# A change to a kernel

A Trainium2 kernel in raw Bass. Each change is traced through the code before it is run; then its result is given, and at the end why.

## The inputs

From the reference program:

~~~python
D_MODEL = 1024
BATCH = 1
SEQ = 512
DEPTH = 2
GRID_W = 64
CTX_LEN = 256
D_MIX = D_MODEL
D_FOURIER = D_MIX // 2
FOURIER_GROUPS = 8
FOURIER_GW = D_FOURIER // FOURIER_GROUPS
D_MLSTM = D_MIX - D_FOURIER
MLSTM_HEADS = 4
MLSTM_HD = D_MLSTM // MLSTM_HEADS
N_GATE = 4 * MLSTM_HEADS
D_IN = D_FOURIER + 2 * D_MLSTM + N_GATE
CONV_K = 3
CHUNK = 128
D_FF = 2816
N_MOD = 9
FFN_RES = 0.5
EPS = 1e-6
kernel_name = "hybrid_fourier_mlstm_macaron_dit"
_drawn_inputs = setup_inputs
def setup_inputs(seed: int = 0) -> dict:
    key = jax.random.key(seed)
    ks = jax.random.split(key, 20)
    nrm = lambda k, shape, s: jax.random.normal(k, shape, jnp.float32) * s
    forget_bias = jnp.linspace(3.0, 6.0, MLSTM_HEADS, dtype=jnp.float32)
    gb = nrm(ks[14], (DEPTH, 4, MLSTM_HEADS), 0.1)
    gb = gb + jnp.stack([jnp.zeros_like(forget_bias), forget_bias,
                         jnp.zeros_like(forget_bias), forget_bias])[None]
    return {
        "x": nrm(ks[0], (BATCH, SEQ, D_MODEL), 1.0),
        "c": nrm(ks[1], (BATCH, D_MODEL), 1.0),
        "ctx": nrm(ks[2], (BATCH, CTX_LEN, D_MODEL), 1.0),
        "c_ctx": nrm(ks[3], (D_MODEL,), 1.0),
        "w_ada": nrm(ks[4], (DEPTH, D_MODEL, N_MOD * D_MODEL), 0.5 * D_MODEL ** -0.5),
        "b_ada": nrm(ks[5], (DEPTH, N_MOD * D_MODEL), 0.02),
        "norm_w": 1.0 + nrm(ks[6], (DEPTH, 6, D_MODEL), 0.05),
        "w_ff_in": nrm(ks[7], (DEPTH, 2, D_MODEL, 2 * D_FF), D_MODEL ** -0.5),
        "w_ff_out": nrm(ks[8], (DEPTH, 2, D_FF, D_MODEL), D_FF ** -0.5),
        "w_in": nrm(ks[9], (DEPTH, D_MODEL, D_IN), D_MODEL ** -0.5),
        "w_fmix": nrm(ks[10], (DEPTH, FOURIER_GROUPS, FOURIER_GW, FOURIER_GW), FOURIER_GW ** -0.5),
        "conv_w": nrm(ks[11], (DEPTH, CONV_K, CONV_K, D_MLSTM), (CONV_K * CONV_K) ** -0.5),
        "conv_b": nrm(ks[12], (DEPTH, D_MLSTM), 0.02),
        "w_qkv": nrm(ks[13], (DEPTH, 3, MLSTM_HEADS, MLSTM_HD, MLSTM_HD), MLSTM_HD ** -0.5),
        "gate_b": gb,
        "mlstm_norm_w": 1.0 + nrm(ks[15], (DEPTH, D_MLSTM), 0.05),
        "w_out": nrm(ks[16], (DEPTH, D_MIX, D_MODEL), D_MIX ** -0.5),
    }
def setup_inputs(seed=0):
    import zlib
    import numpy as np
    out = dict(_drawn_inputs(seed))
    spreads = {}
    factors = {'conv_b': 3.072, 'mlstm_norm_w': 4.469}
    for name, (base, spread) in spreads.items():
        noise = np.random.default_rng([zlib.crc32(name.encode()), seed]).standard_normal(out[name].shape)
        drawn = base * np.exp(spread * noise) if base else spread * noise
        out[name] = __import__('jax').numpy.asarray(drawn.astype(out[name].dtype))
    for name, factor in factors.items():
        out[name] = (out[name] * factor).astype(out[name].dtype)
    return out
~~~

## The kernel

This version passes the check below. Parts that the changes do not touch are left out, as marked.

~~~python
from contextlib import ExitStack, contextmanager
import numpy as np
import concourse.bass as bass
from concourse import mybir
F32 = mybir.dt.float32
F32R = mybir.dt.float32r
BF16 = mybir.dt.bfloat16
ALU = mybir.AluOpType
ACT = mybir.ActivationFunctionType
AX_X = mybir.AxisListType.X
P = 128
D = 1024
# ... lines 13 to 18 left out
FC = D_FF // P
# ... lines 20 to 22 left out
SLOT = 2048
# ... lines 24 to 26 left out
START = 1
# ... lines 28 to 46 left out
LEAD = 4
ST = FC - LEAD
def plan():
    subs = []
    units = iter([(n, n // 4 + 4, n % 4) for n in range(4 * (DEPTH * HALVES - 4))])
    slot = hj = y = done = proj = mix = gate = fast = 0
    xn = NT
    for l in range(DEPTH):
        for j in range(3):
            kind = "mix" if j == 1 else "ffn"
# ... lines 57 to 59 left out
            k_slots = 4 if kind == "mix" else FC // 2
            s = dict(l=l, j=j, kind=kind, final=final, groups=groups, k_slots=k_slots, slot=slot, hj=hj, y=y, y_done=done,
                     xn=xn, proj=proj, mix=mix, gate=gate,
                     next=None if final else ((l, j + 1) if j < 2 else (l + 1, 0)))
            s["in_slots"] = 7 if kind == "mix" else FC + LEAD
            s["in_groups"] = [NTL // 2, NTL // 2] if final else [GT, GT]
            s["late"] = s["in_groups"][1]
            s["fast"] = kind == "ffn" and not final
            s["st"] = fast
            s["wide"] = s["in_groups"][0] * P
            s["units_in"] = [[next(units) for _ in range(n)] for n in UNITS_IN.get((l, j), [])]
            s["units_out"] = [{slot_: next(units) for slot_ in of} for of in UNITS_OUT.get((l, j), ((), ()))]
            subs.append(s)
            slot += s["in_slots"] + len(groups) * k_slots
            hj += 2 * len(groups) * k_slots
            y += sum(groups)
            done += sum(groups) - len(groups)
            xn += 0 if final else sum(groups)
            gate += 1
            if kind == "mix":
                mix += 1
            else:
                proj += FC + LEAD
                fast += 0 if final else 1
    return subs
SUBS = plan()
class Count:
    def __init__(self, eng, sem):
        self.eng, self.sem, self.n, self.term = eng, sem, 0, 0
    def mark(self, ins):
        ins.then_inc(self.sem, 1)
        self.n += 1
    def wait(self):
        self.eng.wait_ge(self.sem, self.n + self.term)
    def link(self, ins):
        self.mark(ins)
        self.wait()
    def wait_back(self, back):
        self.eng.wait_ge(self.sem, self.n - back + self.term)
    @contextmanager
    def loop(self, trips, per):
        base = self.n
        with self.eng.Fori(0, trips) as i:
            self.term = i * per
            yield i
        assert self.n - base == per, (self.n - base, per)
        self.term = 0
        self.n = base + trips * per
def scan_k(d, t):
    return (t + 2) % NT if d == 0 else NT - 1 - t
def scan_t(d, k):
# ... lines 111 to 116 stand in the diff
def head_tiles(sub):
    n = sum(sub["groups"])
    return [list(range(min(GT, n))), list(range(GT, n))]
def streams(half):
    return 1 if half >= (DEPTH - 1) * HALVES + 10 else 2
def build(nc, x_in, w_ada0, w_ada_t, c_row_in, w_ff_in, w_ff_out, w_in, w_gates, w_out, w_qkv, cvec_in, gate_b_in,
          b_col_in, nw_col_in, nw_out_in, convw_in, convb_in, hn_w_in, fmix_in, dft_l_in, dft_c_in, dft_g_in, tri_in, x_out, gate_out_rows, nm_store, out):
    ctx = ExitStack()
    with ctx:
        def sb(name, shape, dt=F32):
            return ctx.enter_context(nc.sbuf_tensor(name, shape, dt))
        inner = ExitStack()
        t13 = inner.enter_context(nc.sbuf_tensor("t13", [P, 2, 2, KC // 2, GW], F32R))
        inner.close()
        x = sb("x", [P, NT, D])
        inner = ExitStack()
        xn_hi = inner.enter_context(nc.sbuf_tensor("xn_hi", [P, KC, TOK], F32R))
        xn_lo = inner.enter_context(nc.sbuf_tensor("xn_lo", [P, KC, TOK], F32R))
        inner.close()
        arena = sb("arena", [P, XN + 2 * HG])
        hj_all = sb("hj_all", [P, 2, 4, GW], F32R)
        hj_hi, hj_lo = ([hj_all[:, a, i, :] for i in range(4)] for a in range(2))
        raw = [sb(f"raw{i}", [P, SLOT]) for i in range(2)]
        inner = ExitStack()
        w_sum = inner.enter_context(nc.sbuf_tensor("w_sum", [P, 2, 2, SLOT], F32))
        inner.close()
        w_all = sb("w_all", [P, 2, 2, SLOT], F32R)
        w_hi, w_lo = ([w_all[:, i, a, :] for i in range(2)] for a in range(2))
        acc = sb("acc", [P, 2, HB])
        junk = sb("junk", [P, D], BF16)
        silu_row = sb("silu_row", [P, 2, D])
        ada_col = sb("ada_col", [P, 4, 2])
        gate_row = sb("gate_row", [P, 2, D])
        ident = sb("ident", [P, P])
        ones = sb("ones", [P, 8])
        cvec = sb("cvec", [P, KC, 2])
        silu_c = sb("silu_c", [P, KC, 2])
        b_col = sb("b_col", [P, DEPTH * HALVES * 4])
        nw_col = sb("nw_col", [P, DEPTH, 3, KC])
        nw_out = sb("nw_out", [P, DEPTH, 3, KC])
        vecs = sb("vecs", [P, HALVES, 4, 2])
        m_scale, m_shift = silu_c, cvec
        stat = sb("stat", [P, 6, 8])
        convw = sb("convw", [P, DEPTH, HEADS, 9])
        convb = sb("convb", [P, DEPTH, HEADS])
        hn_w = sb("hn_w", [P, DEPTH, HEADS])
        gate_b = sb("gate_b", [P, DEPTH, 16])
        eps = ones[:, 1:2]
        ps = ctx.enter_context(nc.psum_tensor("ps", [P, 8, 512], F32))
        def at(off, n):
# ... lines 167 to 170 left out
        def gate_weight(par):
            both = w_hi[par][:, 0:KC * 32].rearrange("p (k a j) -> p k a j", k=KC, a=2)
            return both[:, :, 0], both[:, :, 1], raw[par][:, 0:KC * 16].rearrange("p (k j) -> p k j", k=KC)
        def hidden(sub, g, c):
            w = sub["groups"][g] * P
            src = hid_w if sub["final"] else hid[:, g]
            return src[:, c, 0:w] if isinstance(c, int) else src[:, bass.ds(c, 1), 0:w].rearrange("p a w -> p (a w)")
# ... lines 178 to 236 left out
        def gate_out(sub, f, part):
            b, col, _, wd = part
            if sub["final"]:
                src = hid_w[:, bass.ds(f, 1), col:col + wd] if not isinstance(f, int) else hid_w[:, f:f + 1, col:col + wd]
            else:
                src = hid[:, b // 2, bass.ds(f, 1), 0:wd] if not isinstance(f, int) else hid[:, b // 2, f:f + 1, 0:wd]
# ... lines 243 to 254 left out
        def small(n, which="gate", end=A_DFTG):
# ... lines 256 to 295 left out
        S = {}
        for name in (
            "c_in silu_one row_spread first_part x_late mod_made mod_act early_consts consts pool_consts ada0_used x_in "
            "w_raw0 w_raw1 w_hi w_lo w_used "
# ... lines 300 to 307 left out
        ).split():
# ... lines 309 to 311 left out
        N_SLOTS = SUBS[-1]["slot"] + SUBS[-1]["in_slots"] + SUBS[-1]["k_slots"]
# ... lines 313 to 322 left out
        def out_steps(sub, g, loop, per):
            k = sub["k_slots"]
# ... lines 325 to 342 left out
        def norm_work(sub, g, s):
# ... lines 344 to 346 left out
            if sub["kind"] == "ffn" and g == 0 and not sub["final"]:
                t = t // 2 if t % 2 == 0 else -1
                c = lo = c // 2 if c % 2 == 0 else -1
            if sub["kind"] == "mix" and g == 0:
# ... lines 351 to 354 left out
        def norm_stages(sub, g):
            if sub["kind"] == "ffn" and g == 0 and not sub["final"]:
                return 2 * sub["groups"][g] + 2
            if sub["kind"] == "mix" and g == 0:
# ... lines 359 to 366 left out
        def mixer_act(act, sub, split_w, first_out, late_split, load_constants, gate_store):
            m, n0 = sub["mix"], sub["slot"]
# ... lines 369 to 371 left out
            def evac(ch):
                n = n0 + ch // 2 + (1 if ch >= 4 else 0)
                act.wait_ge(S["w_used"], 2 * n + ch % 2 + 1 + START)
# ... lines 375 to 384 left out
            def split(s):
# ... lines 386 to 399 left out
            split(2)
            evac(2)
            evac(3)
            split(3)
            conv_silu(0)
            split(4)
# ... lines 406 to 412 left out
            split(5)
# ... lines 414 to 416 left out
            split(6)
# ... lines 418 to 425 left out
            split(7)
# ... lines 427 to 441 left out
            split(8)
# ... lines 443 to 507 left out
        def mixer_dve(dve, own, sub, split_w, first_out, gate_cols):
            m, n0, l = sub["mix"], sub["slot"], sub["l"]
# ... lines 510 to 514 left out
            def split(s):
# ... lines 516 to 535 left out
            def gates_copy():
                dve.wait_ge(S["w_used"], 2 * (n0 + 3) + START)
# ... lines 538 to 591 left out
            split(2)
            conv(0)
            split(3)
# ... lines 595 to 597 left out
            split(4)
# ... lines 599 to 601 left out
            split(5)
            gates_max()
            gates_m()
            split(6)
# ... lines 606 to 608 left out
            split(7)
# ... lines 610 to 680 left out
            dve.wait_ge(S["w_used"], 2 * (n0 + 7) + START)
            link(nc.vector.memset(vtok[:, :, HD:HV], 1.0))
            link(nc.vector.memset(cst[:, :, 0, :], 0.0))
            split(8)
# ... lines 685 to 703 left out
        def head_out(pe, sub, h, b):
            mh = 4 * sub["mix"] + h
# ... lines 706 to 711 left out
        def mixer_pe(pe, sub, turn_late, banks_free, gate_rows):
            mm = nc.tensor.matmul
            m, n0 = sub["mix"], sub["slot"]
# ... lines 715 to 717 left out
            def chunk(ch, groups):
                n = n0 + ch // 2 + (1 if ch >= 4 else 0)
                pe.wait_ge(S["w_lo"], n + 1 + START)
                if ch >= 4:
                    pe.wait_ge(S["win_evac"], 12 * m + ch - 2)
                hi = w_hi[n % 2][:].rearrange("p (k n) -> p k n", k=KC)
                lo = w_lo[n % 2][:].rearrange("p (k n) -> p k n", k=KC)
# ... lines 725 to 751 left out
            pe.wait_ge(S["w_lo"], n + 1 + START)
            both = w_hi[n % 2][:, 0:KC * 32].rearrange("p (k j) -> p k j", k=KC)
# ... lines 754 to 794 left out
            def project(h, a):
# ... lines 796 to 798 left out
                elif a == 2:
# ... lines 800 to 893 left out
        def _(sp):
            loop = plain_loop(sp)
            def load(n, par, src, width=SLOT, split=None):
                if not isinstance(n, int) or n >= 2:
                    sp.wait_ge(S["w_lo"], n - 1 + START)
                dst = raw[par][:, 0:width] if split is None else raw[par][:].rearrange("p (c n) -> p c n", c=split)
                sp.dma_start(dst, src).then_inc(S[f"w_raw{par}"], 16)
            def unit(count, half, u):
                l, h = divmod(half, HALVES)
                sp.wait_ge(S["ada_used"], 2 * count + START)
                src = w_ada_t[l].rearrange("(h u) p k -> u p h k", u=4)[u, :, h, :]
                sp.dma_start(acc[:].rearrange("p a n -> p (a n)"), src).then_inc(S["ada_raw"], 16)
            def first_half(i):
                src = w_ada0.rearrange("(k p) n -> p k n", p=P)[:, :, i * HB:(i + 1) * HB]
                sp.dma_start(ada0(i), src).then_inc(S["ada_first"][i], 16)
            def last_columns():
                src = w_ada0.rearrange("(k p) n -> p k n", p=P)[:, :, 3 * HB + 2 * P:4 * HB]
                sp.dma_start(ada0_part(), src).then_inc(S["ada_first"][2], 16)
            def first_units(i, units):
                for u in units:
                    sp.dma_start(ada0_t(i)[:, u, :], w_ada_t[0, 4 * i + u]).then_inc(S["ada0_raw"][4 * (i - 2) + u], 16)
            def load_x(tiles, name):
                for t in tiles:
                    sp.dma_start(x[:, t, :], x_in[t]).then_inc(S[name], 16)
            def maxima_store(sub):
                m = sub["mix"]
                sp.wait_ge(S["g_rows"], m + 1)
                for d in range(2):
                    for t in range(NT):
                        p0 = d * 32 + 4 * scan_k(d, t)
                        sp.dma_start(nm_store[:, d, t, :], m_row[p0:p0 + 4]).then_inc(S["nm_st"], 16)
            def maxima_load(sub, h):
                k, n_out = 4 * sub["mix"] + h, sum(sub["groups"])
                if h == 0:
                    sp.wait_ge(S["nm_st"], 16 * 2 * NT * (sub["mix"] + 1))
                    sp.wait_ge(S["w_used"], 2 * (sub["slot"] + 7) + START)
                    sp.wait_ge(S["dft_in"], 32 * (sub["mix"] + 1))
                elif h > 1:
                    sp.wait_ge(S["io_mm"], 2 * (k - 1))
                sp.dma_start(wt(h)[:, :, 0:n_out, :], nm_store[h:h + 1, :, 0:n_out, :].to_broadcast([P, 2, n_out, P])).then_inc(S[f"nm_in{h % 2}"], 16)
            sp.dma_start(cvec[:], cvec_in).then_inc(S["c_in"], 16)
            first_half(0)
            for dst, src in ((b_col[:], b_col_in), (nw_col[:], nw_col_in)):
                sp.dma_start(dst, src).then_inc(S["early_consts"], 16)
            first_units(2, (0, 1))
            first_half(1)
            first_units(2, (2,))
            load_x(range(GT), "x_in")
            first_units(2, (3,))
            first_units(3, range(2))
            last_columns()
            load(0, 0, w_ff_in[0, 0, 0])
            load_x(range(GT, NT), "x_late")
            load(1, 1, w_ff_in[0, 0, 1])
            for dst, src in ((nw_out[:], nw_out_in), (convw[:], convw_in), (convb[:], convb_in), (hn_w[:], hn_w_in), (gate_b[:], gate_b_in)):
                sp.dma_start(dst, src).then_inc(S["consts"], 16)
            for sub in SUBS:
                l, j, n0 = sub["l"], sub["j"], sub["slot"]
                par0 = n0 % 2
                if sub["kind"] == "ffn":
                    for k in range(LEAD):
                        if n0 + k > 1:
                            load(n0 + k, (par0 + k) % 2, w_ff_in[l, j // 2, k])
                    w = w_ff_out[l, j // 2].rearrange("(s c p) n -> s p c n", c=2, p=P)
                    ahead = range(LEAD, FC + LEAD)
                    load(n0 + LEAD, (par0 + LEAD) % 2, w_ff_in[l, j // 2, 0])
                    for k in ahead:
                        if k + 1 in ahead:
                            load(n0 + k + 1, (par0 + k + 1) % 2, w_ff_in[l, j // 2, k + 1 - LEAD])
                        if k == LEAD and sub["fast"] and sub["st"]:
                            sp.wait_ge(S["xs"], sub["xn"])
                            for t in range(NT):
                                sp.dma_start(x_out[t], x[:, t, :]).then_inc(S["xs_out"], 16)
                        if k == FC + LEAD - 1:
                            load(n0 + sub["in_slots"], (par0 + sub["in_slots"]) % 2, w[0], split=2)
                        if sub["fast"] and k >= 2 * LEAD:
                            for what in sub["units_in"][k - 2 * LEAD]:
                                unit(*what)
                else:
                    src = w_in[l].rearrange("(k p) n -> p k n", p=P)
                    for s in range(7):
                        if s == 2:
                            load(n0 + 2, par0, w_gates[l], KC * 16)
                        else:
                            c0 = (D // 2, 3 * D // 4, 0, 0, D // 4, D, 5 * D // 4)[s]
                            load(n0 + s, (par0 + s) % 2, src[:, :, c0:c0 + 256], split=KC)
                    w = w_out[l].rearrange("(s c p) n -> s p c n", c=2, p=P)
                for g in range(len(sub["groups"])):
# ... lines 982 to 989 stand in the diff
                                sp.wait_ge(S["xs_out"], 16 * NT * sub["st"])
                            for t in range(NT):
                                sp.dma_start(x[:, t, :], (x_out if sub["st"] else x_in)[t]).then_inc(S["x_back"], 16)
                        if sub["kind"] == "mix" and g == 0 and s == 1:
                            maxima_store(sub)
                            maxima_load(sub, 0)
                            maxima_load(sub, 1)
                        if sub["kind"] == "mix" and g == 0 and s == 2:
                            maxima_load(sub, 2)
                            maxima_load(sub, 3)
                        if held is not None:
                            unit(*held)
                        held = what
            for p_ in range(NTL):
                sp.wait_ge(S["x_new"], SUBS[-1]["y"] + p_ + 1)
                sp.dma_start(out[p_], x[:, p_, :]).then_inc(S["out_dma"], 16)
            sp.wait_ge(S["out_dma"], 16 * NTL)
        @block.gpsimd
        def _(pool):
            nc.gpsimd.memset(ones[:, 0:1], 1.0)
            nc.gpsimd.memset(eps, EPS)
            nc.gpsimd.memset(ident[:], 0.0).then_inc(S["pool_consts"], 1)
            pool.wait_ge(S["pool_consts"], 1)
            nc.gpsimd.affine_select(out=ident[:], in_=ident[:], compare_op=ALU.not_equal, fill=1.0, base=0,
                                    pattern=[[-1, P]], channel_multiplier=1).then_inc(S["pool_consts"], 1)
            steps = Count(pool, S["fold"])
            def fold(sub, h):
                fold_tmp = junk[:].bitcast(F32)
                lat, low = mixT[:, 1, h, :], mixT[:, 0, h, :]
                w0 = sub["groups"][0] * P
                q, n = NTL * P // 4, NTL * P // 2
                def at_tok(i, count, back=False):
                    src, j = (low, i) if i < w0 else (lat, i - w0)
                    return src[:, j:j - count if j >= count else None:-1] if back else src[:, j:j + count]
                up, down = at_tok(1, q - 1), at_tok(n - 1, q - 1, True)
                up2, down2 = at_tok(n + 1, q - 1), at_tok(2 * n - 1, q - 1, True)
                t_ = [fold_tmp[:, i * q:i * q + q - 1] for i in range(4)]
                spare = [fold_tmp[:, i * q + q - 1:i * q + q] for i in range(2)]
                pool.wait_ge(S["win_evac"], 12 * sub["mix"] + 4 + h + 1)
                if steps.n:
                    steps.wait()
                nc.gpsimd.tensor_tensor(t_[0], up, down2, ALU.add)
                nc.gpsimd.tensor_tensor(t_[1], down, up2, ALU.add)
                nc.gpsimd.tensor_tensor(t_[2], up, down2, ALU.subtract)
                nc.gpsimd.tensor_tensor(t_[3], down, up2, ALU.subtract)
                for i in range(2):
                    ins = nc.gpsimd.tensor_tensor(spare[i], at_tok(i * q, 1), at_tok(n + i * q, 1), ALU.add)
                steps.mark(ins)
                steps.wait()
                for i in range(2):
# ... lines 1040 to 1057 left out
                pool.sem_inc(S["folded"], 1)
            def select(sub, h):
                n_out = sum(sub["groups"])
                pool.wait_ge(S[f"nm_in{h % 2}"], 16 * (HEADS // 2 * sub["mix"] + h // 2 + 1))
                if h:
                    pool.wait_ge(S["cst_sb"], 2 * (HEADS * sub["mix"] + h) - 1)
# ... lines 1064 to 1073 left out
            def sums(sub, q, par, first=False, second=False):
                n, tq = q + (sub["slot"] + 2 * LEAD), q + ST * sub["st"]
                a11, a12, a21, a22 = (raw[par][:, i * HB:(i + 1) * HB] for i in range(4))
                s21 = s_sum(sub["slot"] % 2, first)
                pool.wait_ge(S[f"w_raw{par}"], n * 8 + (16 - 8 * par))
                if second:
                    pool.wait_ge(S["w_used"], 2 * (sub["slot"] + 2 * LEAD) + START)
                elif not first:
# ... lines 1082 to 1089 left out
            pool.wait_ge(S["w_hi"], 1)
            pool.wait_ge(S["w_lo"], START)
            nc.gpsimd.tensor_tensor(w_lo[0][:, 0:SLOT], raw[0][:], w_hi[0][:, 0:SLOT].bitcast(F32), ALU.subtract).then_inc(S["w_lo"], 1)
            pool.wait_ge(S["x_in"], 16 * GT)
            pool.wait_ge(S["x_late"], 16 * (NT - GT))
            for sub in SUBS:
                if sub["kind"] == "ffn":
# ... lines 1097 to 1103 left out
                if sub["kind"] == "mix":
# ... lines 1105 to 1109 left out
        def _(act):
            loop = plain_loop(act)
            def split_w(n, par, narrow=False):
                if isinstance(n, int) and n >= N_SLOTS:
                    return
                act.wait_ge(S[f"w_raw{par}"], n * 8 + (16 - 8 * par))
                if not isinstance(n, int) or n >= 2:
                    act.wait_ge(S["w_used"], n * 2 - 2 + START)
                dst, src = gate_weight(par)[::2] if narrow else (w_hi[par], raw[par][:])
                nc.scalar.activation(dst, src, ACT.Copy).then_inc(S["w_hi"], 1)
            def hj(sub, g, c, hs, b):
                if g == 0:
                    if sub["kind"] == "ffn":
                        act.wait_ge(S["h_done"], sub["proj"] + sub["in_slots"] if sub["final"] else c + (sub["proj"] + LEAD + 1))
                    elif c < HEADS:
                        act.wait_ge(S["f_sb"], HEADS * sub["mix"] + c + 1)
                    else:
                        act.wait_ge(S["mix_done"], HEADS * sub["mix"] + c - HEADS + 1)
                act.wait_ge(S["w_used"], hs - 3 + START)
                w = sub["groups"][g] * P
                nc.scalar.activation(split_h(sub, b)[0][:, 0:w], hidden(sub, g, c), ACT.Copy).then_inc(S["hj_hi"], 1)
            def stage(sub, g, s):
                tiles, y0, x0 = tiles_of(sub)[g], sub["y"] + g * sub["groups"][0], sub["xn"] + g * sub["groups"][0]
                a, b, _, c, _ = norm_work(sub, g, s)
                if sub["kind"] == "mix":
# ... lines 1135 to 1166 left out
            def square_y(sub, g, i):
                n_end = sub["slot"] + sub["in_slots"] + (g + 1) * sub["k_slots"]
                if i < sub["groups"][g] - 1:
                    act.wait_ge(S["y_done"], sub["y_done"] + g * (sub["groups"][0] - 1) + i + 1)
                else:
                    act.wait_ge(S["w_used"], 2 * n_end + START)
# ... lines 1173 to 1193 left out
            def load_constants(sub):
                l, j = sub["l"], sub["j"]
                if sub["kind"] == "mix":
# ... lines 1197 to 1215 left out
            def first_out(sub):
                nb = sub["slot"] + sub["in_slots"]
                for c in range(2):
                    hj(sub, 0, c, 2 * nb + c, nb % 2 * 2 + c)
# ... lines 1220 to 1244 left out
            act.sem_inc(S["modded"], 1)
# ... lines 1246 to 1251 left out
            def gate_silu(sub, k, n, f, s, groups):
                act.wait_ge(S["w_used"], n * 2 + 2 + START)
# ... lines 1254 to 1293 left out
            def pair_hi(sub, i, r, first=False):
                par0 = sub["slot"] % 2
                ins = nc.scalar.activation(pair_out(par0, i, 0), pair_raw(par0, i, raw[r], first), ACT.Copy)
                ins.then_inc(S["w_hi" if i == 3 else "q_hi"], 1)
            def copy_out(sub, i, bank_):
                nc.scalar.activation(fast_tmp(sub, i), ps[:, bank_, 0:sub["wide"]], ACT.Copy).then_inc(S["snap"], 1)
            def fast_in(sub):
                n0, st = sub["slot"], ST * sub["st"]
                par0, n1 = n0 % 2, n0 + 2 * LEAD
                for k, n, f, s in tail_steps(sub):
                    if k < 2 * LEAD - 1:
                        split_w(n + 1, (par0 + s + 1) % 2)
                    else:
                        act.wait_ge(S[f"w_raw{par0}"], n1 * 8 + (16 - 8 * par0))
                        act.wait_ge(S["w_used"], 2 * (n1 - 1) + START)
# ... lines 1309 to 1319 left out
                act.wait_ge(S["w_used"], 2 * n1 + START)
# ... lines 1321 to 1323 left out
                t_hi(sub, 4, 6)
                for q, s in fast_steps(sub, loop, 0):
                    tq, n = q + st, q + n1
                    a, d, b = fast_banks(s)
                    r = (par0 + s + 1) % 2
                    last = isinstance(q, int) and q == ST - 1
                    act.wait_ge(S["prod"], tq * 6 + 1)
                    copy_out(sub, 2 * s, a)
                    if not last:
                        act.wait_ge(S[f"w_raw{r}"], (n + 1) * 8 + (16 - 8 * r))
                        act.wait_ge(S["prod"], tq * 6 + 2)
                        pair_hi(sub, 0, r)
                    act.wait_ge(S["prod"], tq * 6 + 3)
                    copy_out(sub, 2 * s + 1, a)
                    act.wait_ge(S["h_done"], n - n0 + sub["proj"])
                    act.wait_ge(S["prod"], tq * 6 + 4)
                    copy_out(sub, 4, b)
                    if not last:
                        act.wait_ge(S["s_sum"], tq * 2 + 3)
                        pair_hi(sub, 1, r)
                    else:
                        split_w(n + 1, par0)
                    act.wait_ge(S["c11"], tq + 1)
                    nc.scalar.activation(fast_tmp(sub, 2 * s), fast_tmp(sub, 2 * s), ACT.Silu).then_inc(S["silu11"], 1)
                    act.wait_ge(S["prod"], tq * 6 + 6)
                    if not last:
                        act.wait_ge(S["s_sum"], tq * 2 + 4)
                        pair_hi(sub, 2, r)
                    elif not sub["final"]:
                        first_out(sub)
                    act.wait_ge(S["c12"], tq + 1)
                    nc.scalar.activation(fast_tmp(sub, 2 * s + 1), fast_tmp(sub, 2 * s + 1), ACT.Silu).then_inc(S["silu"], 1)
                    if not last:
                        act.wait_ge(S["w_used"], n * 2 + 2 + START)
                        pair_hi(sub, 3, r)
            prev = None
            for sub in SUBS:
                l, j, n0 = sub["l"], sub["j"], sub["slot"]
                par0 = n0 % 2
                if sub["kind"] == "ffn":
                    lead(prev, sub)
                    if sub["final"]:
                        gate_store(sub, 2)
                        act.wait_ge(S["gate_st"], 16 * (sub["gate"] + 1))
                    fast_in(sub)
                else:
                    to_mixer(prev, sub)
                    mixer_act(act, sub, split_w, first_out, lambda i: late_split(prev, sub, i), load_constants, gate_store)
                for g in range(len(sub["groups"])):
                    nb = n0 + sub["in_slots"] + g * sub["k_slots"]
# ... lines 1374 to 1380 stand in the diff
                            act.wait_ge(S["x_new"], sub["y"] + 1)
                            prenorm_stat(sub["xn"], 0, 0)
                    done = 0
                    for s, n, par, what, st in out_steps(sub, g, loop, 0):
                        more = not (isinstance(s, int) and s == sub["k_slots"] - 1)
                        ahead = (pb + par + 1) % 2
# ... lines 1387 to 1397 stand in the diff
                            if s:
                                gate_load(sub)
                            elif sub["kind"] == "ffn" and not sub["final"]:
                                gate_store(sub, 6)
                        if st is not None:
                            stage(sub, 0, st)
                            done = st + 1
                if sub["final"]:
                    evacuate(sub, 0)
                for s in range(done, norm_stages(sub, 0)):
                    stage(sub, 0, s)
                if sub["final"]:
                    break
                prev = sub
        @block.vector
        def _(dve):
            own = Count(dve, S["dve"])
            dve.sem_inc(S["w_lo"], START)
            dve.sem_inc(S["ada_used"], START)
            def split_w(n, par, narrow=False):
                if isinstance(n, int) and n >= N_SLOTS:
                    return
                dve.wait_ge(S["w_hi"], n + 1)
                if not isinstance(n, int) or n >= 2:
                    dve.wait_ge(S["w_used"], n * 2 - 2 + START)
                hi, lo, src = gate_weight(par) if narrow else (w_hi[par], w_lo[par], raw[par][:])
                nc.vector.tensor_tensor(lo, src, hi.bitcast(F32), ALU.subtract).then_inc(S["w_lo"], 1)
            def hj(sub, g, c, q, hs, b):
                w = sub["groups"][g] * P
                hi, lo = split_h(sub, b)
                dve.wait_ge(S["hj_hi"], q + 1)
                dve.wait_ge(S["w_used"], hs - 3 + START)
                nc.vector.tensor_tensor(lo[:, 0:w], hidden(sub, g, c), hi[:, 0:w].bitcast(F32), ALU.subtract).then_inc(S["hj_lo"], 1)
            def unit(count, half, u):
                n_streams = streams(half)
                if u == 0:
                    dve.wait_ge(S["fin_read"], half)
                dve.wait_ge(S["ada_raw"], count * 16 + 16)
                for s in range(n_streams):
                    dve.wait_ge(S["ada_used"], count * 2 + (s + START))
                    ins = nc.vector.scalar_tensor_tensor(out=junk[:], in0=acc[:].rearrange("p a n -> p (a n)"), scalar=1.0,
                                                         in1=silu_row[:, s, :], op0=ALU.mult, op1=ALU.mult,
                                                         accum_out=ada_col[:, u, s:s + 1])
                    ins.then_inc(S["ada_used"], 2 // n_streams)
                if u == 3:
                    finish_units(half, half % HALVES, count + 1)
            def add_bias(h, hl, src):
                bias = b_col[:, bass.ds(h * 4, 4)].unsqueeze(2).to_broadcast([P, 4, 2])
                dst = vecs[:, bass.ds(hl, 1), :, :].rearrange("p a c s -> p (a c) s")
                nc.vector.tensor_tensor(dst, src, bias, ALU.add).then_inc(S["fin_read"], 1)
            def finish_units(h, hl, units):
                dve.wait_ge(S["ada_used"], units * 2 + START)
# ... lines 1450 to 1453 left out
            def gate_cols(sub):
# ... lines 1455 to 1458 left out
                nc.vector.scalar_tensor_tensor(out=half, in0=half, scalar=0.5 if sub["kind"] == "ffn" else 1.0, in1=nw, op0=ALU.mult,
# ... lines 1460 to 1491 left out
            def stage(sub, g, s):
                tiles, y0, x0 = tiles_of(sub)[g], sub["y"] + g * sub["groups"][0], sub["xn"] + g * sub["groups"][0]
                a, b, _, c, lo = norm_work(sub, g, s)
                if sub["kind"] == "mix":
# ... lines 1496 to 1531 left out
            def first_out(sub):
                nb = sub["slot"] + sub["in_slots"]
                for c in range(2):
                    hj(sub, 0, c, sub["hj"] + c, 2 * nb + c, nb % 2 * 2 + c)
# ... lines 1536 to 1576 left out
            dve.sem_inc(S["mod_made"], 1)
# ... lines 1578 to 1582 left out
            dve.wait_ge(S["w_lo"], 1 + START)
# ... lines 1584 to 1634 left out
            def pair_lo(sub, q, i, r, first=False):
                par0, tq = sub["slot"] % 2, q + ST * sub["st"]
                if i == 3:
                    dve.wait_ge(S["w_hi"], q + (sub["slot"] + 2 * LEAD + 1))
# ... lines 1639 to 1642 left out
                ins.then_inc(S["w_lo" if i == 3 else "q_lo"], 1)
            def fast_in(sub):
# ... lines 1645 to 1674 left out
                for q in range(ST):
# ... lines 1676 to 1680 left out
                    last = q == ST - 1
                    g_h, u_h = fast_tmp(sub, 2 * s), fast_tmp(sub, 2 * s + 1)
                    dve.wait_ge(S["snap"], tq * 3 + 1)
                    dve.wait_ge(S["prod"], tq * 6 + 2)
                    nc.vector.tensor_tensor(g_h, g_h, ps[:, d, 0:w], ALU.add).then_inc(S["c11"], 1)
                    if not last:
                        pair_lo(sub, q + 1, 0, r)
                    if units:
                        unit(*units[0])
                    dve.wait_ge(S["snap"], tq * 3 + 3)
                    dve.wait_ge(S["prod"], tq * 6 + 5)
                    nc.vector.tensor_tensor(p5, p5, ps[:, a, 0:w], ALU.add).then_inc(S["c22"], 1)
                    if not last:
                        pair_lo(sub, q + 1, 1, r)
                    else:
                        split_w(n + 1, par0)
                    dve.wait_ge(S["prod"], tq * 6 + 6)
                    nc.vector.tensor_tensor(u_h, u_h, ps[:, b, 0:w], ALU.add).then_inc(S["c12"], 1)
                    if not last:
                        pair_lo(sub, q + 1, 2, r)
                    elif not sub["final"]:
                        first_out(sub)
                    if len(units) > 1:
                        unit(*units[1])
                    dve.wait_ge(S["silu11"], tq + 1)
                    dve.wait_ge(S["w_used"], n * 2 + 2 + START)
                    nc.vector.tensor_tensor(fast_out(sub, 0, f), g_h, ps[:, a, 0:w], ALU.mult)
                    dve.wait_ge(S["silu"], n - n0 + (sub["proj"] + 1))
                    dve.wait_ge(S["c22"], tq + 1)
                    nc.vector.tensor_tensor(fast_out(sub, 1, f), u_h, p5, ALU.mult).then_inc(S["h_done"], 1)
                    if not last:
                        pair_lo(sub, q + 1, 3, r)
            prev = None
            for sub in SUBS:
                l, j, n0 = sub["l"], sub["j"], sub["slot"]
                par0 = n0 % 2
                if sub["kind"] == "ffn":
                    lead(prev, sub)
                    if sub["final"]:
                        gate_cols(sub)
                    fast_in(sub)
                else:
                    to_mixer(prev, sub)
                    mixed = mixer_dve(dve, own, sub, split_w, first_out, gate_cols)
                if sub["next"]:
                    if sub["kind"] == "ffn":
                        gate_cols(sub)
                    make_mod(*sub["next"])
                for g in range(len(sub["groups"])):
                    nb = n0 + sub["in_slots"] + g * sub["k_slots"]
                    q0 = sub["hj"] + g * 2 * sub["k_slots"]
# ... lines 1732 to 1738 stand in the diff
                            prenorm_rs(sub["xn"], 0)
                    done = 0
                    for s, n, par, what, st in out_steps(sub, g, own.loop, 0):
# ... lines 1742 to 1752 stand in the diff
                            unit(*what)
                        if st is not None:
                            stage(sub, 0, st)
                            done = st + 1
                if sub["final"]:
                    evacuate(sub, 0)
                for s in range(done, norm_stages(sub, 0)):
                    stage(sub, 0, s)
                if sub["final"]:
                    break
                prev = sub
        @block.tensor
        def _(pe):
            loop = plain_loop(pe)
            mm = nc.tensor.matmul
            pe.sem_inc(S["w_used"], START)
            def project_in(sub, n, par, b, groups=(0, 1)):
                pe.wait_ge(S["w_lo"], n + 1 + START)
                hi = w_hi[par][:].rearrange("p (c k n) -> p k c n", k=KC, c=2)
                lo = w_lo[par][:].rearrange("p (c k n) -> p k c n", k=KC, c=2)
                for c in range(2):
                    for k in range(KC):
                        for i, (w, xx) in enumerate(((hi, xn_hi), (hi, xn_lo), (lo, xn_hi))):
                            for part, col, t0, wd in in_parts(sub, groups):
                                ins = mm(ps[:, 4 * b + part + c, col:col + wd], w[:, k, c, :], xx[:, k, t0:t0 + wd],
                                         start=(k == 0 and i == 0), stop=(k == KC - 1 and i == 2))
                ins.then_inc(S["w_used"], 2)
            def product(par0, block_, xx, bank_, start):
                i = 2 * (block_ // 2)
                hi, lo = (w[:, (block_ - i) * HB:(block_ - i + 1) * HB] for w in pair_at(par0, block_ // 2))
                for k in range(4):
                    c = slice(k * P, (k + 1) * P)
                    for a, (w, x_) in enumerate(((hi, xx[0]), (hi, xx[1]), (lo, xx[0]))):
                        ins = mm(ps[:, bank_, 0:xx[0].shape[-1]], w[:, c], x_[:, k, :], start=start and k == 0 and a == 0,
                                 stop=k == 3 and a == 2, skip_group_check=True)
                return ins
            def fast_slot(sub, q, s):
                n0, tq = sub["slot"], q + ST * sub["st"]
                par0, n = n0 % 2, q + (n0 + 2 * LEAD)
                a, d, b = fast_banks(s)
                pe.wait_ge(S["h_done"], q + (sub["proj"] + 2 * LEAD - 1))
                pe.wait_ge(S["q_lo"], tq * 3 + 1)
                product(par0, 0, x_block(sub, 0, 0), a, True).then_inc(S["prod"], 1)
                product(par0, 1, x_block(sub, 1, 0), d, True).then_inc(S["prod"], 1)
                pe.wait_ge(S["q_lo"], tq * 3 + 2)
                pe.wait_ge(S["t_lo"], 4 * sub["st"] + 2)
                pe.wait_ge(S["snap"], tq * 3 + 1)
                product(par0, 2, t_block(sub, 2), a, False).then_inc(S["prod"], 1)
                product(par0, 3, t_block(sub, 1), b, True).then_inc(S["prod"], 1)
                pe.wait_ge(S["q_lo"], tq * 3 + 3)
                pe.wait_ge(S["t_lo"], 4 * sub["st"] + 3)
# ... lines 1804 to 1807 left out
                pe.wait_ge(S["w_lo"], n + 1 + START)
# ... lines 1809 to 1811 left out
            def project_out(sub, g, s, n, par, q0, first, last):
                halves = [split_h(sub, 2 * par + c) for c in range(2)]
                hi = w_hi[par][:].rearrange("p (c n) -> p c n", c=2)
                lo = w_lo[par][:].rearrange("p (c n) -> p c n", c=2)
                pe.wait_ge(S["w_lo"], n + 1 + START)
# ... lines 1817 to 1823 left out
                n_tiles = sub["groups"][g]
                if last or (first and g == 1):
                    pe.wait_ge(S["hj_lo"], s * 2 + (q0 + 2))
# ... lines 1827 to 1836 left out
                for c in range(2):
                    pe.wait_ge(S["hj_lo"], s * 2 + (q0 + c + 1))
                    opening = sub["kind"] == "mix" and first and c == 0
                    for i in ((1, 2, 0) if n_tiles == 3 else (1, 0)) if opening else range(n_tiles):
                        if opening:
                            heads = HEADS * (sub["mix"] + 1)
# ... lines 1843 to 1917 left out
            for sub in SUBS:
                n0 = sub["slot"]
                par0 = n0 % 2
                if sub["kind"] == "ffn":
# ... lines 1922 to 1935 left out
                for g in range(len(sub["groups"])):
                    nb = n0 + sub["in_slots"] + g * sub["k_slots"]
                    q0 = sub["hj"] + g * 2 * sub["k_slots"]
                    pb = nb % 2
                    done = 0
                    for s, n, par, what, st in out_steps(sub, g, loop, 0):
                        dyn = not isinstance(s, int)
                        project_out(sub, g, s, n, (pb + par) % 2, q0,
                                    first=(not dyn and s == 0), last=(not dyn and s == sub["k_slots"] - 1))
                        if sub["kind"] == "mix" and g == 0 and s == 1:
                            head_out(pe, sub, HEADS - 1, 6)
                        if sub["kind"] == "ffn" and not sub["final"] and g == 0 and not dyn and s == 0:
# ... lines 1948 to 2027 left out
~~~

## The check

Each version is built for the chip and then run in the instruction-level simulator with its race detector on. The run must end, and the outputs must be finite and agree with the reference within bounds. A version can fail by a data race, a semaphore race, a deadlock, NaN or inf, wrong values, a read of memory that it has not written, or a refusal by the build. The simulator fills memory that was never written with NaN and refuses most reads of bytes that still belong to an earlier tile.

## Change 1, to the kernel above

~~~diff
--- before.py
+++ after.py
@@ -111,6 +111,22 @@
     return (k + 4) % NT if d == 0 else NT - 1 - k
 def scan_col(d, k, h):
     return d * 32 + k * 4 + h
+KEPT = 2
+KEEP = ('mix', 'ffn')
+def kept(sub, g, s):
+    return g == 1 and sub["kind"] in KEEP and isinstance(s, int) and s < KEPT
+def kept_next(sub, g, s):
+    if isinstance(s, int) and s == sub["k_slots"] - 1:
+        return g + 1 < len(sub["groups"]) and kept(sub, g + 1, 0)
+    return isinstance(s, int) and kept(sub, g, s + 1)
+def out_row(sub, g, s):
+    if g == 0 or sub["kind"] not in KEEP:
+        return s
+    return s + (sub["k_slots"] - KEPT) if kept(sub, g, s) else s - KEPT
+def out_chunk(sub, g, s, u):
+    if kept(sub, g, s) or isinstance(s, int):
+        return 2 * out_row(sub, g, s) + u
+    return s * 2 + (u - 2 * KEPT * (g == 1 and sub["kind"] in KEEP))
 def tiles_of(sub):
     first = sub["groups"][0]
     return [list(range(first)), list(range(first, sum(sub["groups"])))]
@@ -982,8 +998,11 @@
                     pb = (n0 + sub["in_slots"] + g * sub["k_slots"]) % 2
                     held = None
                     for s, n, par, what, st in out_steps(sub, g, loop, 0):
-                        if sub["kind"] == "mix" or g or not isinstance(s, int) or s:
-                            load(n, (pb + par) % 2, w[s], split=2)
+                        if kept(sub, g, s):
+                            sp.wait_ge(S["w_lo"], n - 1 + START)
+                            sp.sem_inc(S[f"w_raw{(pb + par) % 2}"], 16)
+                        elif sub["kind"] == "mix" or g or not isinstance(s, int) or s:
+                            load(n, (pb + par) % 2, w[out_row(sub, g, s)], split=2)
                         if sub["fast"] and g == 0 and isinstance(s, int) and s == 1:
                             sp.wait_ge(S["prod"], 6 * ST * (sub["st"] + 1) - 1)
                             if sub["st"]:
@@ -1374,7 +1393,7 @@
                     pb = nb % 2
                     if g or sub["final"]:
                         for c in range(2):
-                            hj(sub, g, c, 2 * nb + c, 2 * pb + c)
+                            hj(sub, g, out_chunk(sub, g, 0, c), 2 * nb + c, 2 * pb + c)
                     if g == 1:
                         evacuate(sub, 0)
                         if sub["kind"] == "mix":
@@ -1387,11 +1406,15 @@
                         if sub["kind"] == "mix" and g and 0 < s < sub["groups"][0]:
                             prenorm_scale(sub["xn"] + s, s, s)
                         if more:
-                            hj(sub, g, s * 2 + 2, n * 2 + 2, 2 * ahead)
-                        if sub["kind"] == "ffn" or g or s:
+                            hj(sub, g, out_chunk(sub, g, s + 1, 0), n * 2 + 2, 2 * ahead)
+                        if kept_next(sub, g, s):
+                            if g == 0:
+                                act.wait_ge(S["w_hi"], n + 1)
+                                act.sem_inc(S["w_hi"], KEPT)
+                        elif sub["kind"] == "ffn" or g or s:
                             split_w(n + 1, ahead)
                         if more:
-                            hj(sub, g, s * 2 + 3, n * 2 + 3, 2 * ahead + 1)
+                            hj(sub, g, out_chunk(sub, g, s + 1, 1), n * 2 + 3, 2 * ahead + 1)
                         if sub["kind"] == "mix" and g and s == 0:
                             prenorm_scale(sub["xn"], 0, 0)
                         if g == 0 and isinstance(s, int) and s < 2:
@@ -1732,7 +1755,7 @@
                     pb = nb % 2
                     if g or sub["final"]:
                         for c in range(2):
-                            hj(sub, g, c, q0 + c, 2 * nb + c, 2 * pb + c)
+                            hj(sub, g, out_chunk(sub, g, 0, c), q0 + c, 2 * nb + c, 2 * pb + c)
                     if g == 1:
                         evacuate(sub, 0)
                         if sub["kind"] == "mix":
@@ -1742,11 +1765,15 @@
                         more = not (isinstance(s, int) and s == sub["k_slots"] - 1)
                         ahead = (pb + par + 1) % 2
                         if more:
-                            hj(sub, g, s * 2 + 2, s * 2 + (q0 + 2), n * 2 + 2, 2 * ahead)
-                        if sub["kind"] == "ffn" or g or s:
+                            hj(sub, g, out_chunk(sub, g, s + 1, 0), s * 2 + (q0 + 2), n * 2 + 2, 2 * ahead)
+                        if kept_next(sub, g, s):
+                            if g == 0:
+                                dve.wait_ge(S["w_lo"], n + 1 + START)
+                                dve.sem_inc(S["w_lo"], KEPT)
+                        elif sub["kind"] == "ffn" or g or s:
                             split_w(n + 1, ahead)
                         if more:
-                            hj(sub, g, s * 2 + 3, s * 2 + (q0 + 3), n * 2 + 3, 2 * ahead + 1)
+                            hj(sub, g, out_chunk(sub, g, s + 1, 1), s * 2 + (q0 + 3), n * 2 + 3, 2 * ahead + 1)
                         if sub["kind"] == "mix" and g == 0 and s == 1:
                             mixed(HEADS - 1)
                         if what is not None:
~~~

### Trace

1. The hunks in order.
 - Helpers: `KEPT = 2`, `kept`, `kept_next`, `out_row` and `out_chunk`, which map an output step to a weight row and to hidden chunks.
 - SP: for kept steps the DMA into `raw[par]` becomes a wait on `w_lo` and `sem_inc` of `w_raw{par}` by 16. Other loads use `w[out_row(...)]`.
 - Scalar, before the loop: chunk index of `hj`.
 - Scalar, in the loop: chunk indices of `hj`. `split_w(n + 1, ...)` is skipped for kept slots, and `w_hi` is raised by 2 once.
 - Vector, before the loop: chunk index of `hj`.
 - Vector, in the loop: the same, with `w_lo` raised by 2 once.
 - The tensor queue is unchanged. No allocation, PSUM bank or shape changes.

2. Which weights sit in which buffer? Let N be the last slot of group 0, `n = nb0 + k_slots - 1`. Slots N-1 and N hold rows k-2 and k-1. Group 1 begins at N+1, and PE uses `(pb + par) % 2`, the slot's parity. Slot N+1 shares its buffer with N-1, and N+2 with N. For an ffn k = 11: `out_row` gives 0+9 = 9 and 1+9 = 10 for the kept steps, then s=2 gives 0, s=6 gives 4, s=10 gives 8. For the mixer k = 4: 2, 3, 0, 1. Every row is used once, and each kept row is the one its parity holds.

3. Do the hidden chunks follow the rows? Ffn group 1: before the loop `out_chunk(sub, 1, 0, c)` gives 18, 19. At s=0, s+1=1 gives 20, 21. At s=1, s+1=2 gives 0, 1. At s=9 it gives 16, 17. Mixer: 4,5 / 6,7 / 0,1 / 2,3. Group 0 gives 2(s+1) and 2(s+1)+1, the old `s * 2 + 2` and `s * 2 + 3`. A dynamic s in group 1 gives `s * 2 + (u - 4)` at the shifted s, matching row s-2. Scalar and vector call with identical chunk arguments, so hi and lo halves come from one chunk. The sum over chunks is merely permuted; PE keeps `first` at s=0 and `last` at s=k-1.

4. Are the chunks now read first in group 1 ready? `hj` on scalar waits for `h_done`, `f_sb` or `mix_done` only when `g == 0`. Group 0 has already reached c=21 in the ffn, waiting `c + (sub["proj"] + LEAD + 1)`, and c=7 in the mixer, waiting `HEADS * sub["mix"] + 4`. Both stand earlier in the same scalar program. The vector read follows `dve.wait_ge(S["hj_hi"], q + 1)`, whose q is unchanged. This closes for readiness.

5. `w_hi`. Splitting slot N brings it to N+1. At s=k-1 of group 0 scalar does `act.wait_ge(S["w_hi"], n + 1)`, then adds 2: N+3. In group 1, s=0: `kept_next` is true, g is 1, nothing is added. At s=1 `kept(sub, 1, 2)` is false, so `split_w(N+3)` runs and gives N+4, what vector's `w_hi >= n + 1` asks. The wait before the increment keeps an earlier activation's completion from coming after the jump. With `final` the scalar and vector loops over `SUBS` break after that sub-layer. If its `groups` has a single entry, `g + 1 < len(...)` is false and `split_w` returns on `N_SLOTS`; `N_SLOTS` adds a single `k_slots`, which fits that.

6. `w_lo`. Vector waits for N+1+START at the same point and adds 2, giving N+3+START. PE for slot N+1 asks N+2+START, for N+2 it asks N+3+START. Both come from that increment, after vector has observed completion of slot N's subtraction. At s=1 the split of N+3 makes N+4+START, the value PE needs there. For the first ffn with nb0 = 26, N = 36: w_lo goes 38, 40, 41 (START is 1), and PE asks 39, 40, 41.

7. Can a kept buffer be overwritten before its second use? The next writer of the N-1/N+1 buffer is `split_w(N+3)`, which waits `w_used >= 2(N+3) - 2 + START = 2N+4+START`. PE adds 2 per slot, so that is the end of slot N+1. Slot N+4 likewise waits for the end of N+2. The TensorE increment comes with its matmuls, which complete in program order by the Trainium skill's TensorE page. Vector's `split_w` has the same wait.

8. `w_raw` and the raw buffers. SP at N+1 waits `w_lo >= N + START`, so slot N-1 is split; its DMA had delivered all 16, since scalar waited on it. SP then adds 16 to that parity's semaphore. At N+2 it waits N+1+START, which covers slot N, and adds 16 to the other. Could this increment meet a pending wait for slot N-1 or N? No: those waits lie before the hi split, which `w_lo` follows. The load of N+3 waits N+2+START and lands in a `raw` whose readers of slot N-1 are done; N+4 waits N+3+START, and slot N's readers are done too. Scalar at N+3 asks `n * 8 + (16 - 8 * par)`, sixteen per slot of that parity: in the example n=39, par=1 asks 320 = 20 slots, 19 before it (one by `sem_inc`) and its DMA. The DMA page warns against two DMAs in flight on one semaphore. Here the substitute is made only with none in flight on that parity, and the next DMA follows it in SP's program, so no partial count can be mistaken.

9. Deadlock? SP's waits for N+1 and N+2 need only slots N-1 and N. SP's load of N+3 needs vector's jump, which is placed after vector's `hj` work for group 0; at s=k-1 `more` is false, so only its completed split precedes. Vector depends there on nothing from SP beyond slot N. Scalar's jump needs only its own split. No cycle.

10. The mixer's group 0: s=0 skips its split, as `split(8)` in the mixer produced slot n0+8. s=1 splits n0+9, s=2 splits n0+10, s=3 takes the kept branch with N = n0+10. In group 1, s=3 splits the next sub-layer's first slot, as before.

11. Dynamic steps: is group 1's s=1 a Python integer in every queue? The body of `out_steps` is left out. If s=1 were inside a loop, `kept` would be false and row -1 would be asked. The printed SP, PE and scalar lines show integer s=1 for group 0 and for the mixer; for ffn group 1 it is not shown. No printed line shows the fault.

12. A second place decided by omitted lines: low chunks of `hid[:, 1]` are read about two slots later, and `stage(sub, 0, st)` writes norm output in the arena during group 1. Is a low chunk's area reused there on a `w_used` value? The stage bodies and the arena map are left out. Group 1's hidden block is still being read until the last slot in the old order also, so only reuse of already consumed chunks would break; none is printed.

13. Weighing. Row, chunk and parity maps agree for 11 and 4 slots, and all four semaphore ledgers balance. The riskiest new access is PE's second read of `w_hi`/`w_lo` at N+1, closed by `w_used >= n * 2 - 2 + START` before the next split. What remains is unseen arena reuse (a race) and the unseen step list. The forecast is a pass.

Verdict before the run: it passes the check (chance of passing: 80 in 100).

### Result

The version passed the check. It also gave the right result on a Trainium2 chip.

## Why change 1 passed

A near version failed with a semaphore race:

~~~text
SemaphoreRace: Activation (I-1851) increments semaphore 114:s_w_hi from 37 to 38 and is not ordered after DVE (I-4971)'s wait for it >= 36, which can be met by Activation (I-1838) (incremented it to 36) and also by this update: on hardware the wait may pass after either.
~~~

From that version to this one:

~~~diff
--- before.py
+++ after.py
@@ -1409,5 +1409,7 @@
                             hj(sub, g, out_chunk(sub, g, s + 1, 0), n * 2 + 2, 2 * ahead)
                         if kept_next(sub, g, s):
-                            act.sem_inc(S["w_hi"], 1)
+                            if g == 0:
+                                act.wait_ge(S["w_hi"], n + 1)
+                                act.sem_inc(S["w_hi"], KEPT)
                         elif sub["kind"] == "ffn" or g or s:
                             split_w(n + 1, ahead)
@@ -1766,5 +1768,7 @@
                             hj(sub, g, out_chunk(sub, g, s + 1, 0), s * 2 + (q0 + 2), n * 2 + 2, 2 * ahead)
                         if kept_next(sub, g, s):
-                            dve.sem_inc(S["w_lo"], 1)
+                            if g == 0:
+                                dve.wait_ge(S["w_lo"], n + 1 + START)
+                                dve.sem_inc(S["w_lo"], KEPT)
                         elif sub["kind"] == "ffn" or g or s:
                             split_w(n + 1, ahead)
~~~

The change could most easily have broken where the scalar queue raises `w_hi` without an engine instruction. `sem_inc` is a sequencer instruction. The Trainium skill's PSUM page says the sequencer waits only until earlier instructions are dispatched, not until they complete.

In the first ffn the last two group 0 output slots are 35 and 36, whose splits raise `w_hi` to 36 and 37. The near version then issued `act.sem_inc(S["w_hi"], 1)` with no wait. Its message names this update, 37 to 38, against a DVE wait for >= 36, which is `dve.wait_ge(S["w_hi"], n + 1)` for slot 35. If a split were still in flight, the bare increment could supply the missing count, and the vector engine would subtract a `w_hi` tile not yet written.

Here `act.wait_ge(S["w_hi"], n + 1)` with n = 36 requires 37 first. Every earlier split has then signalled, so no wait up to 37 can be met by the jump. The jump of `KEPT` gives 39, and `split_w` of slot 39 gives 40, as vector asks. `dve.wait_ge(S["w_lo"], n + 1 + START)` does the same for `w_lo`, from 38 to 40. The near message names only `w_hi`; that `w_lo` had the same fault there is likely, not run.

The trace in hindsight. The forecast was right. Step 5 decided it: "The wait before the increment keeps an earlier activation's completion from coming after the jump" is the point the near version's message proves. Step 6 does the same for `w_lo`, and 38, 40, 41 against 39, 40, 41 recount correctly, as does 320 in step 8. Step 13 named the buffer reuse as the riskiest access; its closing line holds, but the near version broke at step 5's place.

Step 7's count of 2 per output slot rests on left-out lines. Steps 11 and 12 left open the integer steps of ffn group 1 and arena reuse under the new chunk order; the simulator pass settles both for the simulator, and the chip run gave the right result.

To carry over. When a kept buffer replaces a split and a bare `sem_inc` stands in for its completion count, check that the same queue first waits for the semaphore to reach the full count of its earlier engine instructions, or that the increment is otherwise ordered after them or after the waits that count them, since a sequencer increment can overtake them.
